# A change to a kernel

A Trainium2 kernel in raw Bass. Each change is traced through the code before it is run; then its result is given, and at the end why.

## The inputs

From the reference program:

~~~python
D_MODEL = 1024
BATCH = 1
SEQ = 256
DEPTH = 1
D_MIX = D_MODEL
HG_WIDTH = D_MIX // 2
HG_DK = 128
HG_DV = 128
HG_HEADS = HG_WIDTH // HG_DV
HG_CHUNK = 64
NSA_WIDTH = D_MIX - HG_WIDTH
NSA_DH = 64
NSA_HEADS = NSA_WIDTH // NSA_DH
NSA_KV_HEADS = 2
NSA_GROUP = NSA_HEADS // NSA_KV_HEADS
CMP_LEN = 32
CMP_STRIDE = 16
SLC_LEN = 64
SLC_TOPK = 16
WIN = 512
Q_BLOCK = 128
PLE_DIM = 256
PEER_HEADS = 8
PEER_NKEYS = 128
PEER_N = PEER_NKEYS * PEER_NKEYS
PEER_DKEY = 256
PEER_TOPK = 16
PEER_TOKEN_BLOCK = 128
EPS = 1e-6
KV_WIDTH = NSA_KV_HEADS * NSA_DH
SPLIT_SIZES = (HG_WIDTH, HG_WIDTH, HG_WIDTH, HG_WIDTH, NSA_WIDTH,
               KV_WIDTH, KV_WIDTH, KV_WIDTH, KV_WIDTH, KV_WIDTH, KV_WIDTH, 3 * NSA_HEADS)
SPLIT_POINTS = tuple(int(v) for v in np.cumsum(SPLIT_SIZES)[:-1])
D_IN = int(sum(SPLIT_SIZES))
DEPTH_2 = 2
GRID_W = 64
CTX_LEN = 256
N_MIXERS = 4
HEAD_DIM = 64
ROPE_THETA = 10000.0
NA_HEADS = 16
NA_WIN_H = 8
NA_WIN_W = 16
GQA_HEADS = 16
SWA_HEADS = 16
def setup_inputs(seed=0):
    out = dict(first_inputs(seed))
    for name, value in second_inputs(seed + 1).items():
        if name != "x":
            out[name + "_2"] = value
    return out
def setup_inputs(seed=0):
    import zlib
    import numpy as np
    out = dict(_drawn_inputs(seed))
    spreads = {}
    factors = {'hg_lb_logits': 5.987,
     'hg_out_norm': 4.235,
     'nsa_q_norm': 3.884,
     'nsa_k_norm': 4.191,
     'cmp_pe': 2.918,
     'nsa_out_norm': 3.095,
     'ffn_norm': 2.823,
     'ple_gate_norm': 8.0,
     'ada_b_2': 3.045,
     'norm_mix_2': 8.0,
     'norm_ffn_2': 8.0,
     'norm_final_2': 2.718,
     'na_rpb_2': 8.0,
     'gqa_q_gain_2': 8.0,
     'gqa_k_gain_2': 8.0}
    for name, (base, spread) in spreads.items():
        noise = np.random.default_rng([zlib.crc32(name.encode()), seed]).standard_normal(out[name].shape)
        drawn = base * np.exp(spread * noise) if base else spread * noise
        out[name] = __import__('jax').numpy.asarray(drawn.astype(out[name].dtype))
    for name, factor in factors.items():
        out[name] = (out[name] * factor).astype(out[name].dtype)
    return out
~~~

## The kernel

This version passes the check below. Parts that the changes do not touch are left out, as marked.

~~~python
from contextlib import ExitStack
import numpy as np
import concourse.bass as bass
from concourse import mybir
F32 = mybir.dt.float32
F32R = mybir.dt.float32r
I32 = mybir.dt.int32
BF16 = mybir.dt.bfloat16
U32 = mybir.dt.uint32
ACT = mybir.ActivationFunctionType
ALU = mybir.AluOpType
AX = mybir.AxisListType
P = 128
D = 1024
C = D // P
T = 256
TB = T // P
# ... lines 18 to 53 left out
NSA_ORDER = [h for c in range(NSA_G) for h in (c, NSA_G + c)]
GQA_ORDER = [h for k in (0, 2) for c in range(4) for h in (4 * k + c, 4 * k + 4 + c)]
# ... lines 56 to 107 left out
    def at(self, n):
        return self.base + n
    def advance(self, n):
        self.base += n
def build(nc, dr):
    ctx = ExitStack()
    with ctx:
        def sem(name):
            return ctx.enter_context(nc.semaphore(name))
        def signal(name):
            return Signal(sem(name))
# ... lines 119 to 134 left out
        ps = ctx.enter_context(nc.psum_tensor("ps", [P, 8, 512], F32))
# ... lines 136 to 144 left out
        act_evacuated = signal("act_evacuated")
        dve_evacuated = signal("dve_evacuated")
        squares_done = signal("squares_done")
        sums_done = signal("sums_done")
        root_done = signal("root_done")
        rstd_done = signal("rstd_done")
        scaled_done = signal("scaled_done")
        rounded_done = signal("rounded_done")
        parted_done = signal("parted_done")
        dve_squares = signal("dve_squares")
        pairs_done = signal("pairs_done")
        early_squares = signal("early_squares")
        early_sums = signal("early_sums")
        folded = signal("folded")
        ada_out = signal("ada_out")
# ... lines 160 to 225 left out
        def split_hi(act, g):
# ... lines 227 to 230 left out
            act.activation(whi[:, n % SPLIT, 0:w], raw[:, g % RAW, 0:w], ACT.Copy).then_inc(hi_done, 1)
# ... lines 232 to 242 left out
        class Parted:
# ... lines 244 to 247 left out
            def act(self, act, before):
                if self.loaded:
                    act.wait_ge(self.loaded, 16)
                for c in range(self.chunks):
                    before(c)
                    act.activation(self.parts[0][:, c, :], self.src[:, c, :], ACT.Copy).then_inc(rounded_done.h, 1)
# ... lines 254 to 264 left out
        class Norm:
# ... lines 266 to 268 left out
            def buffers(self, own):
                def ob(name, shape):
                    return own.enter_context(nc.sbuf_tensor(numbered(name), shape, F32))
# ... lines 272 to 302 left out
            def act(self, act, before):
# ... lines 304 to 314 left out
                if self.parts:
                    for c in range(C):
                        before(c)
                        act.wait_ge(scaled_done.h, scaled_done.at(c + 1))
                        for s in range(self.segs):
                            t = self.segment(s)
                            kind, add = (ACT.Copy, {}) if self.shift is None else (ACT.Identity, {"bias": self.shift(c, s)})
# ... lines 322 to 377 left out
        def product_stage(first, x, tiles, before=None, sync=None, then=None, last=None, fold=False, also=None):
# ... lines 379 to 505 left out
        def copied(n, dst, scale=None):
            if n % 2 == 0:
                return (lambda act, place: act.activation(dst, place, ACT.Copy, scale=1.0 if scale is None else scale)), None
            if scale is None:
                return None, lambda dve, place: dve.tensor_copy(dst, place)
            return None, lambda dve, place: dve.tensor_scalar(dst, place, scale, None, ALU.mult)
# ... lines 512 to 558 left out
        class AdaLot:
# ... lines 560 to 588 left out
            def row_act(self, act, t):
# ... lines 590 to 592 left out
                act.activation(self.rows[:, t % 2, :], ps[:, self.banks[t % 2], :], ACT.Copy).then_inc(ada_rows_out, 1)
            def out_act(self, act):
                a, b = self.a, self.b
                act.wait_ge(ada_turned, b)
                act.activation(mod[:, :, :, :].rearrange("p l j s -> p (l j s)")[:, 8 * a:8 * b], ps[:, self.banks[2], 0:8 * (b - a)],
                               ACT.Copy).then_inc(ada_out.h, 1)
# ... lines 599 to 603 left out
        def mb(name, shape):
            return mixer.enter_context(nc.sbuf_tensor(name, shape, F32))
# ... lines 606 to 637 left out
        product_stage(at_in, aH, wide_tiles(len(chunks), T, lambda n: copied(n, chunks[n]))
                      + [(4, 2, 512, [("tall", slice(0, 512), b * P, *copied(b, hg_v[:, b, :])) for b in range(TB)]),
                         (4, 2, 280, [("tall", slice(0, 280), b * P, *copied(b, nv[:, b, :])) for b in range(TB)])],
# ... lines 641 to 644 left out
        with ExitStack() as own, nc.Block() as block:
            def ob(name, shape):
                return own.enter_context(nc.sbuf_tensor(name, shape, F32))
# ... lines 648 to 663 left out
            def _(act):
# ... lines 665 to 682 left out
                for b in range(TB):
                    act.wait_ge(hg_pe, 3 + b)
                    act.activation(kiT[:, b, :], ps[:, 2 + b, :], ACT.Copy).then_inc(hg_act, 1)
# ... lines 686 to 795 left out
        with ExitStack() as own, nc.Block() as block:
# ... lines 797 to 839 left out
            def _(act):
# ... lines 841 to 843 left out
                for i in range(2):
                    act.wait_ge(cmp_pe_step, 1 + i)
                    act.activation(hid[:, i, :], ps[:, 5 + i, 0:N_CMP], ACT.Copy).then_inc(cmp_act, 1)
# ... lines 847 to 851 left out
        scores_done, biased, max_done = signal("scores_done"), signal("biased"), signal("max_done")
        exp_done, probs_done, turned = signal("exp_done"), signal("probs_done"), signal("turned")
        turned_out, attended, attended_out = signal("turned_out"), signal("attended"), signal("attended_out")
        probs_link, output_hi = signal("probs_link"), signal("output_hi")
        with ExitStack() as own, nc.Block() as block:
            def ob(name, shape):
                return own.enter_context(nc.sbuf_tensor(name, shape, F32))
# ... lines 859 to 864 left out
            pT = ob("nsa_pT", [P, 2, 512])
            cT = ob("nsa_cT", [N_CMP, 2, P])
            units = [(c, half, qb) for c in range(NSA_G) for half in range(2) for qb in range(TB)]
            N = len(units)
# ... lines 869 to 874 left out
            def _(pe):
                for i in range(N + 5):
                    if i < N:
# ... lines 878 to 880 left out
                        if i >= 2:
                            pe.wait_ge(max_done.h, max_done.at(i - 1))
# ... lines 883 to 886 left out
                        pe.matmul(ps[:, 2, 0:N_CMP], q, kcn[r, :], start=True, stop=True).then_inc(scores_done.h, 1)
                    if 0 <= i - 3 < N:
                        u = i - 3
                        pe.wait_ge(probs_done.h, probs_done.at(u + 1))
                        if u >= 2:
                            pe.wait_ge(turned_out.h, turned_out.at(u - 1))
                        for j in range(4):
                            pe.transpose(ps[:, 3 + u % 2, j * P:j * P + P], pr[:, u % DEEP, j * P:j * P + P], k("ident"))
                        if u >= 1:
                            pe.wait_ge(turned_out.h, turned_out.at(u))
                        pe.transpose(ps[0:N_CMP, 5, 0:P], pr[:, u % DEEP, 512:W3], k("ident")).then_inc(turned.h, 1)
                    if 0 <= i - 5 < N:
# ... lines 899 to 902 left out
                        pe.wait_ge(turned_out.h, turned_out.at(u + 1))
# ... lines 904 to 906 left out
                        pe.matmul(o, nv[:, 0, vcol], pT[:, u % 2, 0:P], start=True, stop=False)
                        pe.matmul(o, nv[:, 1, vcol], pT[:, u % 2, P:2 * P], start=False, stop=False)
                        pe.matmul(o, nv[:, 0, wcol], pT[:, u % 2, 2 * P:3 * P], start=False, stop=False)
                        pe.matmul(o, nv[:, 1, wcol], pT[:, u % 2, 3 * P:4 * P], start=False, stop=False)
                        pe.matmul(o, vcs[:, vcol], cT[:, u % 2, :], start=False, stop=True).then_inc(attended.h, 1)
            @block.vector
            def _(dve):
                for i in range(N + 6):
                    new, old = i < N, 0 <= i - 2 < N
# ... lines 916 to 918 left out
                    if old:
                        u, s3 = i - 2, (i - 2) % DEEP
                        qu, h3 = units[u][2], 3 * head_of(u)
                        dve.wait_ge(exp_done.h, exp_done.at(3 * u + 3))
                        dve.scalar_tensor_tensor(out=pr[:, s3, 512:W3], in0=pr[:, s3, 512:W3], scalar=1.0, in1=cmask[:, qu, :],
                                                 op0=ALU.mult, op1=ALU.mult, accum_out=sums[:, s3, 2:3]).then_inc(probs_link.h, 1)
                    if new:
                        dve.wait_ge(scores_done.h, scores_done.at(i + 1))
# ... lines 927 to 941 left out
                    if new:
                        dve.wait_ge(biased.h, biased.at(2 * i + 2))
                        dve.tensor_reduce(nm[:, at, 0:2], sc[:, i % 2, 0:512].rearrange("p (a t) -> p a t", a=2), AX.X, ALU.max, negate=True).then_inc(max_done.h, 1)
# ... lines 945 to 948 left out
                    if 0 <= i - 6 < N:
                        w = i - 6
                        c, half, qw = units[w]
                        dve.wait_ge(attended.h, attended.at(w + 1))
# ... lines 953 to 960 left out
            def _(act):
                for i in range(N + 4):
                    if 0 <= i - 4 < N:
                        u = i - 4
                        act.wait_ge(turned.h, turned.at(u + 1))
                        if u >= 2:
                            act.wait_ge(attended.h, attended.at(u - 1))
                        act.activation(pT[:, u % 2, :], ps[:, 3 + u % 2, :], ACT.Copy)
                        act.activation(cT[:, u % 2, :], ps[0:N_CMP, 5, 0:P], ACT.Copy).then_inc(turned_out.h, 1)
                    if i < N:
                        act.wait_ge(max_done.h, max_done.at(i + 1))
                        if i >= DEEP:
                            act.wait_ge(turned.h, turned.at(i - DEEP + 1))
                        for j, (a, b) in enumerate(((0, 256), (256, 512), (512, W3))):
                            acc = {"accum_out": sums[:, i % DEEP, j:j + 1]} if j < 2 else {}
                            act.activation(pr[:, i % DEEP, a:b], sc[:, i % 2, a:b], ACT.Exp, bias=nm[:, i % DEEP, j:j + 1], **acc).then_inc(exp_done.h, 1)
        for s, n in ((scores_done, 1), (biased, 2), (max_done, 1), (exp_done, 3), (probs_link, 4), (probs_done, 1),
                     (turned, 1), (turned_out, 1), (attended, 1), (attended_out, 1)):
            s.advance(n * N)
# ... lines 980 to 985 left out
        product_stage(at_wout, aH, wide_tiles(C, T, add_to_tokens), before=Parted(mixT, aH, C), then=ffn_norm)
# ... lines 987 to 990 left out
        def pb(name, shape, dt=F32):
            return keys_space.enter_context(nc.sbuf_tensor(name, shape, dt))
# ... lines 993 to 997 left out
        product_stage(at_wq, xH, wide_tiles(PK_SETS, T, lambda j: copied(j, qT[:, j, :])), before=ffn_norm)
# ... lines 999 to 1030 left out
        def routed_before(i):
            return sum(place_of(r) < i for r in range(BATCHES))
        def late(i):
            return BATCH * routed_before(i)
        def late_upto(i):
            return sum(late(j) > 0 for j in range(i + 1))
# ... lines 1037 to 1040 left out
        with nc.Block() as block:
# ... lines 1042 to 1097 left out
            def _(act):
                for n in range(8):
                    g, b = n // 2, n % 2
                    act.wait_ge(top_pe, n + 1)
                    act.activation(ks[:, b, 4 * g:4 * g + 4, :].rearrange("p j n -> p (j n)"), ps[:, 4 * b + g, :], ACT.Copy).then_inc(top_act, 1)
                split_hi(act, at_u[2])
                def weigh(r):
                    act.wait_ge(hot, r + 1)
                    for q in range(BATCH):
                        t = BATCH * r + q
                        ins = act.activation(ohs[:, r % 2, 1, q, :], ohs[:, r % 2, 1, q, :], ACT.Copy, scale=wT[:, t:t + 1])
                    ins.then_inc(hot_weighted, 1)
                for i in range(GROUPS):
# ... lines 1111 to 1128 left out
                    if i == TURN_AT - 1:
                        act.wait_ge(keys_turned, 1)
                        act.activation(keyT[:, :, :].rearrange("p i t -> p (i t)"), ps[:, 3, :], ACT.Copy)
                        act.activation(wT[:, :], ps[:, 7, 0:T], ACT.Copy).then_inc(keys_ready, 1)
                    if i == ROUTE_AT - 1:
                        weigh(0)
                    for r in batches_at(i):
                        act.wait_ge(route_mm, r + 1)
                        act.activation(gbuf[:, i + 1:GROUPS, BATCH * r:BATCH * r + BATCH], route_view(r)[:, i + 1:GROUPS, :],
                                       ACT.Copy).then_inc(route_copied, 1)
# ... lines 1139 to 1143 left out
            def _(dve):
# ... lines 1145 to 1162 left out
                for b in range(TB):
                    def best(n, ns, values, s8, i8, load):
                        nonlocal done
                        for turn in range(2):
                            for j in range(n):
                                if turn == 0:
# ... lines 1169 to 1171 left out
                                dve.max(s8(j, turn), values(j)).then_inc(top_dve, 1)
                                keep_up(ns)
                            done += n
                            for j in range(n):
                                dve.wait_ge(top_dve, done - n + j + 1)
                                dve.max_index(i8(j, turn), s8(j, turn), values(j)).then_inc(top_dve, 1)
                                keep_up(ns + 50)
                            done += n
                            if turn == 0:
# ... lines 1181 to 1264 left out
        with ExitStack() as own, nc.Block() as block:
# ... lines 1266 to 1295 left out
            def _(act):
                for i in range(GROUPS):
# ... lines 1298 to 1304 left out
                    act.activation(gh[:, i % 3, :], gbuf[:, i, :], ACT.Copy).then_inc(gates_hi, 1)
# ... lines 1306 to 1322 left out
                dve.tensor_tensor(hT[:, :, :].rearrange("p c t -> p (c t)"), hT[:, :, :].rearrange("p c t -> p (c t)"),
                                  ps[:, 0:4, :].rearrange("p b n -> p (b n)"), ALU.add)
        ada_out.advance(1)
        split_upto[0] = after_values
        peer.close()
        h2 = ctx.enter_context(nc.sbuf_tensor("h2", [P, C, TT], F32))
        x2H = [ctx.enter_context(nc.sbuf_tensor(n, [P, C, TT], F32R)) for n in ("x2_hi", "x2_lo")]
        x2 = ctx.enter_context(nc.sbuf_tensor("x2", [P, C, TT], F32))
        ctx_loaded, mod_step = sem("ctx_loaded"), sem("mod_step")
        def mix_norm(i):
            return Norm(h2, TT, lambda c, s: gs1[:, i, c, s:s + 1], lambda c, s: mod[:, i, c, s:s + 1], segs=2, parts=x2H, dst=x2,
                        logs=True, early=True)
        def ffn_norm_of(i, w):
            return Norm(h2[:, :, 0:w], w, lambda c, s: gs2[:, i, c, s:s + 1], lambda c, s: mod[:, i, 3 * C + c, s:s + 1],
                        segs=w // T, parts=[y[:, :, 0:w] for y in x2H], dst=x2[:, :, 0:w], logs=w > T, early=True)
        def finish_modulations(dve):
            every = mod[:, :, :, :].rearrange("p l j s -> p (l j) s")
            dve.tensor_tensor(every, every, v("ada_b", 0, LAYERS * N_MOD * C).unsqueeze(2).broadcast_to([P, LAYERS * N_MOD * C, 2]), ALU.add).then_inc(mod_step, 1)
            dve.wait_ge(mod_step, 1)
            for i in range(LAYERS):
                for g, name, at in ((gs1, "mix2", C), (gs2, "ffn2", 4 * C)):
                    dve.scalar_tensor_tensor(out=g[:, i, :, :], in0=mod[:, i, at:at + C, :], scalar=1.0,
                                             in1=v(name, i * C, C).unsqueeze(2).broadcast_to([P, C, 2]), op0=ALU.add, op1=ALU.mult)
        with ExitStack() as own:
            def ob(name, shape, dt=F32):
                return own.enter_context(nc.sbuf_tensor(name, shape, dt))
            xgH = [ob(n, [P, C, T], F32R) for n in ("xg_hi", "xg_lo")]
            pT_in, pH = ob("pT_in", [P, 2, T]), [ob(n, [P, 2, T], F32R) for n in ("pT_hi", "pT_lo")]
            sg = ob("sg", [P, C, T])
            p_loaded, ple_step = sem("p_loaded"), sem("ple_step")
            def load_streams(sp):
                sp.dma_start(pT_in[:, :, :], dr["p_t"]).then_inc(p_loaded, 16)
                sp.dma_start(h2[:, :, T:TT], dr["ctx_t"]).then_inc(ctx_loaded, 16)
            def gate(n):
                return (lambda act, place: act.activation(sg[:, n, :], place, ACT.Sigmoid)), None
            def gated(n):
                def add(dve, place):
                    if n == 0:
                        dve.wait_ge(act_evacuated.h, act_evacuated.at(C))
                        dve.wait_ge(ctx_loaded, 16)
                    dve.tensor_tensor(sg[:, n, :], sg[:, n, :], place, ALU.mult).then_inc(ple_step, 1)
                    dve.wait_ge(ple_step, n + 1)
                    return dve.tensor_tensor(h2[:, n, 0:T], hT[:, n, :], sg[:, n, :], ALU.add)
                return None, add
            mix0_norm = mix_norm(0)
            product_stage(at_ple, xgH, wide_tiles(C, T, gate) + [(1, 2, 512, [("wide", j * P, slice(0, T), *gated(4 * t + j)) for j in range(4)])
                                                                 for t in range(2)],
                          before=Norm(hT, T, lambda c, s: v("ple_norm", c), parts=xgH), also=(Parted(pT_in, pH, 2, after=C, loaded=p_loaded), 2),
# ... lines 1371 to 1377 stand in the diff
                pr = x2[:, :, :].rearrange("p c t -> p (c t)")[:, 0:3 * 1024].rearrange("p (s n) -> p s n", s=3)
                whole = x2[:, :, :].rearrange("p c t -> p (c t)")[:, 3 * 1024:4 * 1024].rearrange("p (s n) -> p s n", s=2)
                nm = own.enter_context(nc.sbuf_tensor(name + "_nm", [P, 3, 2], F32))
                sums = own.enter_context(nc.sbuf_tensor(name + "_sums", [P, 3, 2 * PER], F32))
                inv = own.enter_context(nc.sbuf_tensor(name + "_inv", [P, 2, 2 * PER], F32))
                spread = own.enter_context(nc.sbuf_tensor(name + "_spread", [P, 512], F32))
                pT = own.enter_context(nc.sbuf_tensor(name + "_pT", [P, 2, 1024], F32))
                def nk(u):
                    return steps[u][1][0].shape[-1]
                def scores(i):
                    return ps[:, 2 * (i % 2):2 * (i % 2) + 2, 0:nk(i)]
                def turns(u):
                    return 2 * nk(u) // 512
                owner = []
                for i in range(N + 4):
                    if 0 <= i - 2 < N:
                        owner += [("turn", i - 2, t) for t in range(turns(i - 2))]
                    if i >= 6 and (i - 6) % PER == 0 and (i - 6) // PER < BLOCKS:
                        owner.append(("norm", (i - 6) // PER, 0))
                place_of_use = {o: n for n, o in enumerate(owner)}
                def turn_bank(o):
# ... lines 1399 to 1412 stand in the diff
                        if i < N:
                            q, keys, _, _, _ = steps[i]
                            if i >= 2:
                                pe.wait_ge(exp_done.h, exp_done.at(2 * (i - 1)))
                            for half in range(2):
                                mm = pe.matmul(scores(i)[:, half, :], q[half], keys[half], start=True, stop=True)
                            mm.then_inc(scores_done.h, 1)
                        if 0 <= i - 2 < N:
                            u = i - 2
                            pe.wait_ge(exp_done.h, exp_done.at(2 * u + 2))
                            for t in range(turns(u)):
                                free_bank(("turn", u, t))
                                for n in range(4):
                                    half, j = divmod(4 * t + n, nk(u) // P)
                                    mm = pe.transpose(ps[:, turn_bank(("turn", u, t)), n * P:n * P + P],
                                                      pr[:, u % 3, half * 512 + j * P:half * 512 + j * P + P], k("ident"))
                                mm.then_inc(turned.h, 1)
                        if 0 <= i - 3 < N:
# ... lines 1431 to 1437 stand in the diff
                            for j in range(last + 1):
                                for half in range(2):
                                    at = half * nk(u) + j * P
                                    mm = pe.matmul(ps[64 * half:64 * half + 64, 6 + b % 2, s * P:s * P + P], values[half][j], pT[:, u % 2, at:at + P],
                                                   start=(j == 0), stop=(j == last))
                            mm.then_inc(attended.h, 1)
                            if s == PER - 1:
                                pe.wait_ge(inverse_done.h, inverse_done.at(b + 1))
                                free_bank(("norm", b, 0))
                                for n in range(2 * PER):
                                    half, at = n % 2, n // 2 * P
                                    mm = pe.matmul(ps[64 * half:64 * half + 64, turn_bank(("norm", b, 0)), at:at + P],
                                                   inv[:, b % 2, n:n + 1].broadcast_to([P, 64]), k("ident"), start=True, stop=True)
                                mm.then_inc(norm_turned.h, 1)
                @block.vector
                def _(dve):
                    if bias_loaded:
                        dve.wait_ge(bias_loaded, 16)
                    n_bias = 0
                    for i in range(N + 6):
                        if i < N:
                            bias = steps[i][2]
                            dve.wait_ge(scores_done.h, scores_done.at(i + 1))
                            if i >= 3:
                                dve.wait_ge(exp_done.h, exp_done.at(2 * (i - 2)))
                            if bias is not None:
                                dve.tensor_tensor(scores(i)[:, :, 0:T], scores(i)[:, :, 0:T], bias, ALU.add).then_inc(biased.h, 1)
                                n_bias += 1
                                dve.wait_ge(biased.h, biased.at(n_bias))
                            dve.tensor_reduce(nm[:, i % 3, :], scores(i), AX.X, ALU.max, negate=True).then_inc(max_done.h, 1)
                        if i >= 5 and (i - 5) % PER == 0 and (i - 5) // PER < BLOCKS:
                            b = (i - 5) // PER
                            dve.wait_ge(exp_done.h, exp_done.at(2 * PER * (b + 1)))
                            if b >= 2:
                                dve.wait_ge(norm_turned.h, norm_turned.at(b - 1))
                            dve.reciprocal(inv[:, b % 2, :], sums[:, b % 3, :]).then_inc(inverse_done.h, 1)
                        if i >= 7 and (i - 7) % PER == 0 and (i - 7) // PER < BLOCKS:
                            b = (i - 7) // PER
                            dve.wait_ge(norm_turned.h, norm_turned.at(b + 1))
                            dve.tensor_copy(spread[:, :], ps[:, turn_bank(("norm", b, 0)), :]).then_inc(spread_done.h, 1)
                            if b >= 2:
# ... lines 1479 to 1484 stand in the diff
                            dve.wait_ge(output_hi.h, output_hi.at(b + 1))
                            dve.tensor_tensor(place[1], whole[:, b % 2, :].rearrange("p (c t) -> p c t", t=P), place[0].bitcast(F32),
                                              ALU.subtract).then_inc(attended_out.h, 1)
                @block.scalar
                def _(act):
                    for i in range(N + 6):
                        if i >= 8 and (i - 8) % PER == 0 and (i - 8) // PER < BLOCKS:
                            b = (i - 8) // PER
                            act.wait_ge(normed.h, normed.at(b + 1))
                            act.activation(steps[PER * b][4][0], whole[:, b % 2, :].rearrange("p (c t) -> p c t", t=P), ACT.Copy).then_inc(output_hi.h, 1)
                        if 0 <= i - 2 < N:
                            u = i - 2
# ... lines 1497 to 1504 stand in the diff
                            if i >= 3:
                                act.wait_ge(turned.h, turned.at(turned_upto(i - 3, turns(i - 3) - 1)))
                            if s == 0 and b >= 3:
                                act.wait_ge(inverse_done.h, inverse_done.at(b - 2))
                            for half in range(2):
# ... lines 1510 to 1516 stand in the diff
        def add_gated(i, n, at, w):
            def go(dve, place):
                for s in range(w // T):
                    o = h2[:, n, s * T:s * T + T]
                    ins = dve.scalar_tensor_tensor(out=o, in0=place[:, s * T:s * T + T], scalar=mod[:, i, at + n, s:s + 1], in1=o, op0=ALU.mult, op1=ALU.add)
                return ins
            return None, go
        def feed_forward(i, w, norm, then):
            parts = [y[:, :, 0:w] for y in x2H]
            with ExitStack() as own:
                hid = [own.enter_context(nc.sbuf_tensor(f"ffn_{n}{i}", [P, FC, w], F32R)) for n in ("hi", "lo")]
                tmp = own.enter_context(nc.sbuf_tensor(f"ffn_tmp{i}", [P, 4, w], F32))
                def activated(t, j):
                    f = 2 * t + j
                    factor = ps[:, 4 * (t % 2) + 2 + j, 0:w]
                    return (lambda act, place: act.activation(tmp[:, f % 4, :], place, ACT.Silu),
                            lambda dve, place: dve.tensor_tensor(tmp[:, f % 4, :], factor, tmp[:, f % 4, :], ALU.mult))
                def parted(t, j):
                    f = 2 * t + j
                    def high(act, place):
                        act.wait_ge(dve_evacuated.h, dve_evacuated.at(4 * t + j + 1))
                        return act.activation(hid[0][:, f, :], tmp[:, f % 4, :], ACT.Copy)
                    return high, lambda dve, place: dve.tensor_tensor(hid[1][:, f, :], tmp[:, f % 4, :], hid[0][:, f, :].bitcast(F32), ALU.subtract)
                product_stage(at_f1[i], parts, [(4, 2, 512, [("wide", j * P, slice(0, w), *(activated(t, j) if j < 2 else parted(t, j - 2)))
                                                             for j in range(4)]) for t in range(FC // 2)], before=norm)
                with nc.Block() as block:
                    g0 = at_f2[i]
                    after = ahead(g0 + FC)
                    @block.sync
                    def _(sp):
                        loads(sp, g0 + FC + RAW)
                    @block.tensor
                    def _(pe):
                        for f in range(FC):
                            n_ = pieces[g0 + f][3]
                            pe.wait_ge(lo_done, n_ + 1)
                            for n in range(C):
                                mm = products(pe, ps[:, n, 0:w], [y[:, n_ % SPLIT, n * P:n * P + P] for y in (whi, wlo)],
                                              [y[:, f, :] for y in hid], f == 0, f == FC - 1)
                            mm.then_inc(piece_used, 1)
                        then.sums(pe, False)
                    @block.scalar
                    def _(act):
                        for g in range(max(g0, split_upto[0]), g0 + FC + len(after)):
                            split_hi(act, g)
                        then.squares(act, 0, C)
                        then.load_table(act)
                    @block.vector
                    def _(dve):
                        for g in range(max(g0, split_upto[0]), g0 + FC + len(after)):
                            split_lo(dve, g)
                        dve.wait_ge(piece_used, pieces[g0 + FC - 1][3] + 1)
                        for n in range(C):
                            add_gated(i, n, 5 * C, w)[1](dve, ps[:, n, 0:w]).then_inc(dve_evacuated.h, 1)
                dve_evacuated.advance(C)
                then.end_early(False)
                split_upto[0] = g0 + FC + len(after)
        with ExitStack() as own:
            def ob(name, shape):
                return own.enter_context(nc.sbuf_tensor(name, shape, F32))
            qT, kT, vt = ob("na_q", [P, C, TT]), ob("na_k", [P, C, TT]), ob("na_v", [P, TT // P, D])
            bias = ob("na_bias", [P, HEADS, TB, T])
            oT = x2H
            bias_loaded = sem("bias_loaded")
            product_stage(at_qkv[0], x2H,
                          wide_tiles(C, TT, lambda n: copied(n, qT[:, n, :], DH ** -0.5)) + wide_tiles(C, TT, lambda n: copied(n, kT[:, n, :]))
                          + [(4, 2, 512, [("tall", slice(0, 512), b * P, *copied(b, vt[:, b, n * 512:n * 512 + 512])) for b in range(TT // P)])
                             for n in range(2)], before=mix0_norm,
                          sync=lambda sp: sp.dma_start(bias[:, :, :, :], dr["na_bias_t"]).then_inc(bias_loaded, 16))
            halves = [slice(0, 64), slice(64, 128)]
            def na_step(c, q0, keys, bias_of, js):
                c0 = c // 4 * 4
                return ([qT[r, c, q0:q0 + P] for r in halves], [kT[r, c, keys] for r in halves], bias_of,
                        [[vt[:, j, h * DH:h * DH + DH] for j in js] for h in (2 * c, 2 * c + 1)],
# ... lines 1591 to 1597 stand in the diff
        feed_forward(0, TT, ffn0_norm, mix1_norm)
        with ExitStack() as own:
            def ob(name, shape):
                return own.enter_context(nc.sbuf_tensor(name, shape, F32))
            qT, kT, vt = ob("gqa_q", [P, C, T]), ob("gqa_k", [P, 2, TT]), ob("gqa_v", [P, TT // P, GQA_KV * DH])
            rope = ob("rope", [P, 2, T])
            swap = ob("swap", [P, P])
            rope_loaded, swap_done, rope_step = sem("rope_loaded"), sem("swap_done"), sem("rope_step")
            sq = ob("gqa_squares", [P, 2 + C // 2, TT])
            def load_rope(sp):
                sp.dma_start(rope[:, :, :].rearrange("p a t -> p (a t)"), dr["rope_consts"][:, 0:2 * T]).then_inc(rope_loaded, 16)
                sp.dma_start(swap[:, :], dr["rope_consts"][:, 2 * T:]).then_inc(rope_loaded, 16)
            def squared(dst, square):
                def go(act, place):
                    act.activation(square, place, ACT.Square)
                    return act.activation(dst, place, ACT.Copy)
                return go, None
            product_stage(at_qkv[1], x2H, wide_tiles(C, T, lambda n: squared(qT[:, n, :], sq[:, 2 + n // 2, n % 2 * T:n % 2 * T + T])) + [
                (2, 4, 256, [("wide", n * P, slice(0, TT), *squared(kT[:, n, :], sq[:, n, :])) for n in range(2)]),
                (2, 4, 256, [("tall", slice(0, 256), b * P, *copied(b, vt[:, b, :])) for b in range(TT // P)])], before=mix1_norm,
                          sync=load_rope)
            groups = [(kT[:, c, :], kT[:, c:c + 1, 0:T], "gqa_k") for c in range(2)]
            groups += [(qT[:, c:c + 2, :].rearrange("p c t -> p (c t)"), qT[:, c:c + 2, :], "gqa_q") for c in range(0, C, 2)]
            NG = len(groups)
            with ExitStack() as inner, nc.Block() as block:
                def ib(name, n):
                    return inner.enter_context(nc.sbuf_tensor(name, [P, n, 512], F32))
                rstd, rot, cosine = ib("gqa_rstd", NG), ib("rot", 2), ib("cosine", 2)
                gq_sum, gq_log, gq_rstd, gq_normed, cos_done, rotated = (
                    sem(n) for n in ("gq_sum", "gq_log", "gq_rstd", "gq_normed", "cos_done", "rotated"))
                def tokens_of(n):
                    return groups[n][1].shape[1] * T
                HALF = NG // 2
                @block.scalar
                def _(act):
                    for batch in (range(HALF), range(HALF, NG)):
                        for n in batch:
                            act.wait_ge(gq_sum, n + 1)
                            act.activation(sq[:, n, :], ps[:, n, :], ACT.Ln, bias=eps[:, :], scale=1.0 / DH).then_inc(gq_log, 1)
                        for n in batch:
                            act.wait_ge(gq_log, n + 1)
                            act.activation(rstd[:, n, :], sq[:, n, :], ACT.Exp, scale=-0.5).then_inc(gq_rstd, 1)
                @block.tensor
                def _(pe):
                    for n in range(NG):
                        pe.matmul(ps[:, n, :], k("ones64"), sq[:, n, :], start=True, stop=True).then_inc(gq_sum, 1)
                    pe.wait_ge(rope_loaded, 32)
                    for n in range(NG):
                        pe.wait_ge(gq_normed, n + 1)
                        if n >= 2:
                            pe.wait_ge(rope_step, n - 1)
                        pe.matmul(ps[:, NG + n % 2, 0:tokens_of(n)], swap[:, :], groups[n][1], start=True, stop=True).then_inc(swap_done, 1)
                def columns(x, n):
                    return x[:, n % 2, 0:tokens_of(n)].rearrange("p (c t) -> p c t", t=T)
                def table(j, n):
                    return rope[:, j:j + 1, :].broadcast_to([P, groups[n][1].shape[1], T])
                @block.vector
                def _(dve):
                    for i in range(NG + 1):
                        if i < NG:
                            x, _, gain = groups[i]
                            dve.wait_ge(gq_rstd, i + 1)
                            dve.scalar_tensor_tensor(out=x, in0=x, scalar=v(gain), in1=rstd[:, i, :], op0=ALU.mult, op1=ALU.mult).then_inc(gq_normed, 1)
                        if i >= 1:
                            n = i - 1
                            dve.wait_ge(swap_done, n + 1)
                            dve.tensor_tensor(columns(rot, n), ps[:, NG + n % 2, 0:tokens_of(n)].rearrange("p (c t) -> p c t", t=T),
                                              table(1, n), ALU.mult).then_inc(rope_step, 1)
                            dve.wait_ge(rope_step, n + 1)
                            dve.wait_ge(cos_done, n + 1)
                            dve.tensor_tensor(groups[n][1], columns(rot, n), columns(cosine, n), ALU.add).then_inc(rotated, 1)
                @block.gpsimd
                def _(pool):
                    pool.wait_ge(rope_loaded, 32)
                    for n in range(NG):
                        pool.wait_ge(gq_normed, n + 1)
                        if n >= 2:
                            pool.wait_ge(rotated, n - 1)
                        pool.tensor_tensor(columns(cosine, n), groups[n][1], table(0, n), ALU.mult).then_inc(cos_done, 1)
            oT = x2H
            halves = [slice(0, 64), slice(64, 128)]
# ... lines 1679 to 1685 stand in the diff
        feed_forward(1, T, ffn1_norm, final_norm)
        with ExitStack() as own, nc.Block() as block:
            final_norm.buffers(own)
            @block.scalar
            def _(act):
                final_norm.act(act, None)
            @block.vector
            def _(dve):
                final_norm.dve(dve, None)
            @block.sync
            def _(sp):
                for part in range(2):
                    c = slice(part * C // 2, part * C // 2 + C // 2)
                    sp.wait_ge(scaled_done.h, scaled_done.at(c.stop))
                    sp.dma_start(dr["out_t"][:, c, :], x2[:, c, 0:T]).then_inc(out_stored, 16)
                sp.wait_ge(out_stored, 32)
def _feature_major(a):
    return np.ascontiguousarray(a.T.reshape(-1, P, a.shape[0]).transpose(1, 0, 2))
def _column(a):
    return a.reshape(-1, P).T
def _tiles(w, width=512, per=2):
    kk, n = w.shape
    return np.ascontiguousarray(w.reshape(kk // (per * P), per, P, n // width, width).transpose(3, 0, 2, 1, 4).reshape(-1, P, per * width))
def _heads(order, width=64):
    return np.concatenate([np.arange(h * width, h * width + width) for h in order])
def _layouts(a):
    f = {n: np.asarray(x) for n, x in a.items()}
    o = {}
    consts, mix_consts, rope = const_tables()
    o["consts"], o["mix_consts"], o["rope_consts"] = consts, mix_consts, rope
    o["x_t"] = _feature_major(f["x"][0])
    o["p_t"] = _feature_major(f["p"][0, 0])
    o["ctx_t"] = _feature_major(f["ctx_2"][0])
    nsa, gqa = _heads(NSA_ORDER), _heads(GQA_ORDER)
    w = f["w_in"][0]
    hq, hf, hi, hg, nq, nkc, nvc, nks, nvs, nkw, nvw, ng = np.split(w, np.cumsum([512] * 5 + [128] * 6), axis=1)
    o["w_in_t"] = [_tiles(hf), _tiles(hq), _tiles(nq[:, nsa]), _tiles(np.concatenate([nkc, nvc, nks, nkw], axis=1)),
                   _tiles(hg), _tiles(hi), _tiles(np.concatenate([nvs, nvw, ng], axis=1), 280)]
    w1 = f["cmp_w1"][0].reshape(2, CMP_LEN, 64, 64)
    both = np.zeros((2, P, CMP_LEN, P), w1.dtype)
    both[:, 0:64, :, 0:64] = w1.transpose(0, 2, 1, 3)
    both[:, 64:, :, 64:] = w1.transpose(0, 2, 1, 3)
    o["cmp_w1_t"] = np.ascontiguousarray(both.reshape(2, P, -1, PIECE).transpose(0, 2, 1, 3).reshape(-1, P, PIECE))
    w2 = np.zeros((P, 2, P), w1.dtype)
    w2[0:64, :, 0:64] = f["cmp_w2"][0].transpose(1, 0, 2)
    w2[64:, :, 64:] = f["cmp_w2"][0].transpose(1, 0, 2)
    o["cmp_w2_t"] = w2
# ... lines 1733 to 1746 left out
    o["qkv1_t"] = [_tiles(g[:, :D][:, gqa]), _tiles(g[:, D:D + kv], kv, 4), _tiles(g[:, D + kv:], kv, 4)]
    o["o1_t"] = _tiles(f["gqa_w_o_2"][0][gqa])
# ... lines 1749 to 1785 left out
~~~

## The check

Each version is built for the chip and then run in the instruction-level simulator with its race detector on. The run must end, and the outputs must be finite and agree with the reference within bounds. A version can fail by a data race, a semaphore race, a deadlock, NaN or inf, wrong values, a read of memory that it has not written, or a refusal by the build. The simulator fills memory that was never written with NaN and refuses most reads of bytes that still belong to an earlier tile.

## Change 1, to the kernel above

~~~diff
--- before.py
+++ after.py
@@ -1371,7 +1371,8 @@
                           sync=load_streams, then=mix0_norm, last=finish_modulations)
         tokens.close()
         norm_turned, normed, inverse_done, spread_done = (signal(n) for n in ("norm_turned", "normed", "inverse_done", "spread_done"))
-        def attention(steps, name, bias_loaded=None):
+        dve_turned_out = signal("dve_turned_out")
+        def attention(steps, name, on_dve, bias_loaded=None):
             N, PER = len(steps), 4
             BLOCKS = N // PER
             with ExitStack() as own, nc.Block() as block:
@@ -1399,14 +1400,21 @@
                     return 4 + place_of_use[o] % 2
                 def turned_upto(u, t):
                     return sum(turns(w) for w in range(u)) + t + 1
+                def copied_upto(u, t):
+                    return sum(on_dve(w, x) == on_dve(u, t) for w in range(u + 1) for x in range(turns(w)) if (w, x) <= (u, t))
                 @block.tensor
                 def _(pe):
+                    def copied(u, t):
+                        if on_dve(u, t):
+                            pe.wait_ge(dve_turned_out.h, dve_turned_out.at(copied_upto(u, t)))
+                        else:
+                            pe.wait_ge(turned_out.h, turned_out.at(copied_upto(u, t)))
                     def free_bank(o):
                         n = place_of_use[o] - 2
                         if n >= 0:
                             kind, u, t = owner[n]
                             if kind == "turn":
-                                pe.wait_ge(turned_out.h, turned_out.at(turned_upto(u, t)))
+                                copied(u, t)
                             else:
                                 pe.wait_ge(spread_done.h, spread_done.at(u + 1))
                     for i in range(N + 4):
@@ -1431,7 +1439,8 @@
                             u = i - 3
                             b, s = divmod(u, PER)
                             values = steps[u][3]
-                            pe.wait_ge(turned_out.h, turned_out.at(turned_upto(u, turns(u) - 1)))
+                            for t in range(turns(u)):
+                                copied(u, t)
                             if s == 0 and b >= 2:
                                 pe.wait_ge(normed.h, normed.at(b - 1))
                             last = nk(u) // P - 1
@@ -1479,6 +1488,14 @@
                                 dve.wait_ge(output_hi.h, output_hi.at(b - 1))
                             dve.wait_ge(spread_done.h, spread_done.at(b + 1))
                             dve.tensor_tensor(whole[:, b % 2, :], ps[:, 6 + b % 2, :], spread[:, :], ALU.mult).then_inc(normed.h, 1)
+                        if 0 <= i - 2 < N:
+                            u = i - 2
+                            for t in range(turns(u)):
+                                if on_dve(u, t):
+                                    if u >= 2:
+                                        dve.wait_ge(attended.h, attended.at(u - 1))
+                                    dve.wait_ge(turned.h, turned.at(turned_upto(u, t)))
+                                    dve.tensor_copy(pT[:, u % 2, 512 * t:512 * t + 512], ps[:, turn_bank(("turn", u, t)), :]).then_inc(dve_turned_out.h, 1)
                         if i >= 8 and (i - 8) % PER == 0 and (i - 8) // PER < BLOCKS:
                             b = (i - 8) // PER
                             place = steps[PER * b][4]
@@ -1497,8 +1514,9 @@
                             if u >= 2:
                                 act.wait_ge(attended.h, attended.at(u - 1))
                             for t in range(turns(u)):
-                                act.wait_ge(turned.h, turned.at(turned_upto(u, t)))
-                                act.activation(pT[:, u % 2, 512 * t:512 * t + 512], ps[:, turn_bank(("turn", u, t)), :], ACT.Copy).then_inc(turned_out.h, 1)
+                                if not on_dve(u, t):
+                                    act.wait_ge(turned.h, turned.at(turned_upto(u, t)))
+                                    act.activation(pT[:, u % 2, 512 * t:512 * t + 512], ps[:, turn_bank(("turn", u, t)), :], ACT.Copy).then_inc(turned_out.h, 1)
                         if i < N:
                             b, s = divmod(i, PER)
                             act.wait_ge(max_done.h, max_done.at(i + 1))
@@ -1510,7 +1528,8 @@
                                 act.activation(pr[:, i % 3, half * 512:half * 512 + nk(i)], scores(i)[:, half, :], ACT.Exp, bias=nm[:, i % 3, half:half + 1],
                                                accum_out=sums[:, b % 3, 2 * s + half:2 * s + half + 1]).then_inc(exp_done.h, 1)
             n_turns = sum(turns(u) for u in range(N))
-            for s, n in ((scores_done, N), (max_done, N), (exp_done, 2 * N), (turned, n_turns), (turned_out, n_turns), (attended, N),
+            n_dve = sum(on_dve(u, t) for u in range(N) for t in range(turns(u)))
+            for s, n in ((scores_done, N), (max_done, N), (exp_done, 2 * N), (turned, n_turns), (turned_out, n_turns - n_dve), (dve_turned_out, n_dve), (attended, N),
                          (norm_turned, BLOCKS), (spread_done, BLOCKS), (normed, BLOCKS), (inverse_done, BLOCKS), (output_hi, BLOCKS), (attended_out, BLOCKS)):
                 s.advance(n)
             biased.advance(sum(s[2] is not None for s in steps))
@@ -1591,7 +1610,7 @@
                         [y[:, c0:c0 + 4, q0:q0 + P] for y in oT])
             steps = [na_step(c, qb * P, slice(0, TT), bias[:, 2 * c:2 * c + 2, qb, :], range(4)) for qb in range(TB) for c in range(C)]
             steps += [na_step(c, T + qb * P, slice(T, TT), None, (2, 3)) for qb in range(TB) for c in range(C)]
-            attention(steps, "na", bias_loaded)
+            attention(steps, "na", lambda u, t: u % 2 == 1 and (t == 1 or u >= TB * C), bias_loaded)
             ffn0_norm = ffn_norm_of(0, TT)
             product_stage(at_o[0], oT, wide_tiles(C, TT, lambda n: add_gated(0, n, 2 * C, TT)), then=ffn0_norm, fold=True)
         mix1_norm = mix_norm(1)
@@ -1679,7 +1698,7 @@
             steps = [([qT[r, c, qb * P:qb * P + P] for r in halves], [kT[r, c // 4, :] for r in halves], None,
                       [[vt[:, j, kv * DH:kv * DH + DH] for j in range(4)] for kv in (c // 4 * 2, c // 4 * 2 + 1)],
                       [y[:, c // 4 * 4:c // 4 * 4 + 4, qb * P:qb * P + P] for y in oT]) for qb in range(TB) for c in range(C)]
-            attention(steps, "gqa")
+            attention(steps, "gqa", lambda u, t: t == 1)
             ffn1_norm = ffn_norm_of(1, T)
             product_stage(at_o[1], oT, wide_tiles(C, T, lambda n: add_gated(1, n, 2 * C, T)), then=ffn1_norm)
         final_norm = Norm(h2[:, :, 0:T], T, lambda c, s: v("final", c), dst=x2[:, :, 0:T], early=True)
~~~

### Trace

1. The hunks, in order.
 - `dve_turned_out = signal(...)`: one new semaphore, made once; `attention` gains the parameter `on_dve`.
 - `copied_upto(u, t)`: a count per copying engine. `copied(u, t)` on PE waits on `dve_turned_out` or `turned_out`; `free_bank` uses it (PSUM banks 4 and 5).
 - PE, step `i-3`: one wait for the whole step becomes one wait per turn, guarding `pT[:, u % 2]`.
 - DVE: a new block copies a turn bank into `pT` after the `normed` block and before the `attended_out` block.
 - ACT: its copy is now under `if not on_dve(u, t)`.
 - Advances: `turned_out` by `n_turns - n_dve`, `dve_turned_out` by `n_dve`.
 - Two call sites pass lambdas: na takes odd u with `t == 1 or u >= TB * C`; gqa takes `t == 1`.

2. Names and Python. `attention(steps, "na", lambda..., bias_loaded)` matches the order `(steps, name, on_dve, bias_loaded=None)`. The inner `copied` is local to the PE function, so it shadows the outer `copied(n, dst, scale)` only there, where that one is not called. On PE the new loop binds `t`, which is not read afterwards; `u`, `b`, `s` are kept. On DVE the block binds `u` and `t`; the following block sets its own `b` and `place`. Nothing is clobbered.

3. Counts, na. TB*C = 16, so N = 32. Steps 0..15 have nk = 512 and turns = 2; steps 16..31 have nk = 256 and turns = 1. n_turns = 48. DVE takes (1,1),(3,1)..(15,1), which is 8, and (17,0),(19,0)..(31,0), another 8: n_dve = 16, ACT 32.
 `copied_upto`: (0,0)→1, (0,1)→2, (1,0)→3 on ACT, (1,1)→1 on DVE, (2,0)→4 on ACT. Middle: (15,1)→8, (17,0)→9. Last: (31,0)→16 on DVE, (30,0)→32 on ACT. Each engine walks u upward and t upward, as the tuple test `(w, x) <= (u, t)` does, so its k-th increment is the k-th counted copy.
 gqa: N = 16, turns = 2, n_dve = 16, ACT 16. The advances equal the increments, so the second call's bases are right.

4. Semaphore race? `dve_turned_out` is incremented only by DVE copies, and `turned_out` within this call only by ACT copies. Every wait targets one engine's own ordered series, and the Trainium skill states that ScalarE and VectorE queues are strict FIFO. `turned` now has both ACT and DVE as waiters, but its incrementer is still PE alone and the value `turned_upto(u, t)` still counts all turns in PE order. Matmuls complete in program order, so that value means the turn's four transposes are done. No fault.

5. Operands. `dve.tensor_copy(pT[:, u % 2, 512*t:512*t+512], ps[:, bank, :])` is [P,512] fp32 from one PSUM bank into SBUF, with `pT` of [P,2,1024] F32. The largest end is 1024. For nk = 256, t = 0 only and 4 transposes fill all 512 columns, so no unwritten column is read. VectorE may read PSUM. Legal, and the values are copied as fp32.

6. Can DVE overwrite `pT` while PE still reads it? Slot u%2 was read by step u-2. DVE waits `attended.at(u - 1)`, which is steps 0..u-2 complete, as ACT does. For u = 2 that is 1, hence step 0. The two writers of a slot in one step cover disjoint 512-column ranges. Closed by `if u >= 2: dve.wait_ge(attended.h, attended.at(u - 1))`.
 PE's read: `for t in range(turns(u)): copied(u, t)` waits for both copies before the value matmuls. For u = 1 of na: `turned_out` at 3 and `dve_turned_out` at 1. Both columns are ordered.

7. Banks 4 and 5. Owners go (0,0) place 0 bank 4, (0,1) bank 5, (1,0) bank 4, (1,1) bank 5, and so on. At i = 6 the order is (4,0) place 8 bank 4, (4,1) place 9 bank 5, norm 0 place 10 bank 4; then (5,0) place 11 bank 5, (5,1) place 12 bank 4.
 In each case `free_bank` waits for place n-2. norm 0 waits for the copy of (4,0); (5,0) waits for (4,1), on ACT in na and on DVE in gqa; (5,1) waits for `spread_done.at(1)`. The owner at n-2 is the last user of that bank, and its reader is now named through `on_dve`. So PE writes never meet a DVE or ACT read of the same bank. Can ACT and DVE read one bank together? A bank holds a single owner at a time and each owner has one reader, so no collision.
 At the 2-to-1 change: (15,1), (16,0), norm 3, (17,0), (18,0). norm 3 waits for (15,1), DVE count 8; (17,0) waits for (16,0) on ACT; (18,0) waits for norm 3's spread. These are right.

8. Does DVE's new in-order wait make a cycle? DVE at trip i does max(i), then any reciprocal and norm work, then the copy of u = i-2, which waits for PE's turn of trip i.
 - That turn needs scores(i), with exp(i-2); exp(i-2) needs only max(i-2), an earlier DVE trip.
 - It needs bank readers from ACT or DVE trip i-1, or a spread from this same DVE trip. At i = 7, (5,1) needs spread 0, and the DVE `normed` block precedes the copy of u = 5 in the text. Had the copy come first, DVE would wait for itself; the position closes it.
 - PE trip i-1 ran attended(i-4), needing copies of DVE or ACT trip i-2. At PE i = 6 `inverse_done` for b = 0 comes from DVE trip 5, ahead of that trip's copy. norm 0's bank needs ACT's copy of (4,0) at ACT trip 6, whose `attended.at(3)` came at PE trip 5.
 - ACT trip 8 waits `normed` from DVE trip 7; DVE trip 8's subtract waits `output_hi` from ACT trip 8's top. DVE's preceding copy of u = 6 needs PE trip 8, whose scores need exp(6) from ACT trip 6 and whose banks for (6,0),(6,1) need (5,0),(5,1), copied at trip 7.
 Every dependence goes to an earlier trip or an earlier place in the same trip.

9. Last trips, gqa: DVE copies u = 15 at i = 17, inside range(22); PE attends it at i = 18 and writes norm 3; spread is at DVE 19 and the subtract at 20. na: u = 31 at i = 33, attend 34, spread 35, subtract 36 < 38. All are within range.

10. Implicit orders lost from ACT? `pr` reuse is held by ACT's wait on `turned` at `turned_upto(i - 3, ...)`, `sums` by `inverse_done`, scores by `exp_done`, banks 6 and 7 by `normed`. None leaned on the ACT copy. DVE neighbours: `spread` and `whole` are touched before or after the copy with their own waits, and the copy shares no bytes with them.

11. One added semaphore against the 256 on the core, of which some are reserved, cannot be totalled, since many declarations are left out; no printed line suggests the limit is near.

12. No fault was met. The riskiest access is the DVE copy of (5,1) from the bank that norm 0 held: it is closed by `spread_done.at(u + 1)` in `free_bank` and by the copy standing after the spread block. The forecast is a pass, with the unseen semaphore total as the small remainder.

Verdict before the run: it passes the check (chance of passing: 92 in 100).

### Result

The version passed the check. It also gave the right result on a Trainium2 chip.

## Why change 1 passed

A near version deadlocked:

~~~text
DeadlockException: Deadlock detected!
simulate(): machine quiescent with 17 timeline(s) still parked — deadlock:
  Core 0: DVE waits for PE, PE waits for DVE.
  Core 0: DVE is stuck at I-17297 (TensorCopy, kernel.py:1484): turned (Sem141) is 27 and must be >= 28. PE I-16693 (Matmult, kernel.py:1435) would add 1, but comes 3 instructions after I-16690, where PE is stuck; 68 more instructions would add to it.
  Core 0: PE is stuck at I-16690 (Matmult, kernel.py:1435): spread_done (Sem171) is 0 and must b
~~~

From that version to this one:

~~~diff
--- before.py
+++ after.py
@@ -1475,12 +1475,4 @@
                                 dve.wait_ge(biased.h, biased.at(n_bias))
                             dve.tensor_reduce(nm[:, i % 3, :], scores(i), AX.X, ALU.max, negate=True).then_inc(max_done.h, 1)
-                        if 0 <= i - 2 < N:
-                            u = i - 2
-                            for t in range(turns(u)):
-                                if on_dve(u, t):
-                                    if u >= 2:
-                                        dve.wait_ge(attended.h, attended.at(u - 1))
-                                    dve.wait_ge(turned.h, turned.at(turned_upto(u, t)))
-                                    dve.tensor_copy(pT[:, u % 2, 512 * t:512 * t + 512], ps[:, turn_bank(("turn", u, t)), :]).then_inc(dve_turned_out.h, 1)
                         if i >= 5 and (i - 5) % PER == 0 and (i - 5) // PER < BLOCKS:
                             b = (i - 5) // PER
@@ -1497,4 +1489,12 @@
                             dve.wait_ge(spread_done.h, spread_done.at(b + 1))
                             dve.tensor_tensor(whole[:, b % 2, :], ps[:, 6 + b % 2, :], spread[:, :], ALU.mult).then_inc(normed.h, 1)
+                        if 0 <= i - 2 < N:
+                            u = i - 2
+                            for t in range(turns(u)):
+                                if on_dve(u, t):
+                                    if u >= 2:
+                                        dve.wait_ge(attended.h, attended.at(u - 1))
+                                    dve.wait_ge(turned.h, turned.at(turned_upto(u, t)))
+                                    dve.tensor_copy(pT[:, u % 2, 512 * t:512 * t + 512], ps[:, turn_bank(("turn", u, t)), :]).then_inc(dve_turned_out.h, 1)
                         if i >= 8 and (i - 8) % PER == 0 and (i - 8) // PER < BLOCKS:
                             b = (i - 8) // PER
~~~

The most fragile place is DVE trip i = 7 of the na call, the turn (5,1), which `on_dve` gives to DVE. The owner order is (4,0), (4,1), norm 0, (5,0), (5,1) at places 8 to 12. So (5,1) takes bank 4 after norm 0, and PE's `free_bank` waits `spread_done.at(1)`. That increment comes from `dve.tensor_copy(spread[:, :], ...)` in the same DVE trip. In the passing version this stands ahead of the turn copy, so DVE frees the bank before it waits on `turned`.

The near version put the copy block before the reciprocal and spread blocks. The message fits exactly: with 16 earlier turns from the NSA loop (inferred from `s.advance(n * N)`), `turned` 27 means 11 turns done, up to (5,0), and 28 is (5,1). PE is stuck on `spread_done` 0; the required value is cut off, and the code gives 1. I-16693 is the fourth transpose of that turn. The 68 others are 36 left in na and 32 in gqa.

The rule comes from the code and message: an in-order engine must not wait on something that needs its own later instruction. The near version was not run on a chip.

The trace in hindsight. The forecast was right. Step 8 decided it: it named (5,1), spread 0 and "Had the copy come first, DVE would wait for itself", which the near run shows; step 7 supplied the places. Two side statements in step 8 are false but harmless. "exp(i-2) needs only max(i-2)": ACT also waits `turned` through `turned_upto(i - 3, ...)` and, at s = 0 with b >= 3, `inverse_done`; both come from earlier trips. "bank readers from ACT or DVE trip i-1": (19,0), at trip 21, follows (17,0), copied at trip 19, which is i-2. The result settles step 11's open semaphore total, a doubt that rested on left-out lines. The counts 48, 16, 32 and the last trips recount correctly.

To carry over. When a copy moves to another in-order engine, follow the bank's previous owner: if that engine also frees the bank in the same trip, its freeing instruction must stand before the new wait.
